# A change to a kernel

A Trainium2 kernel in Tile. Each change is traced through the code before it is run; then its result is given, and at the end why.

## The inputs

From the reference program:

~~~python
D_MODEL = 1024
BATCH = 1
SEQ = 512
DEPTH = 2
N_MIXERS = 3
POOL_WINDOWS = (2, 4, 8, 16)
POOL_GROUPS = len(POOL_WINDOWS)
POOL_GROUP_DIM = D_MODEL // POOL_GROUPS
SGU_CHUNK = 128
SGU_WIDTH = D_MODEL
SGU_HEAD_DIM = 128
SGU_HEADS = SGU_WIDTH // SGU_HEAD_DIM
MLA_HEADS = 16
MLA_Q_LORA = 256
MLA_KV_LORA = 128
MLA_NOPE = 128
MLA_ROPE = 64
MLA_V = 128
ROPE_THETA = 10000.0
Q_BLOCK = 128
D_FF = 4 * D_MODEL
RMS_EPS = 1e-6
LN_EPS = 1e-5
MAX_POS_OFFSET = 4096
N_POOL_LAYERS = len(range(0, DEPTH, N_MIXERS))
N_SGU_LAYERS = len(range(1, DEPTH, N_MIXERS))
N_MLA_LAYERS = len(range(2, DEPTH, N_MIXERS))
DEPTH_2 = 1
HEAD_DIM = 64
D_ATTN = D_MODEL // 2
D_RWKV = D_MODEL - D_ATTN
N_Q_HEADS = D_ATTN // HEAD_DIM
N_KV_HEADS = max(1, N_Q_HEADS // 4)
Q_PER_KV = N_Q_HEADS // N_KV_HEADS
D_KV = N_KV_HEADS * HEAD_DIM
WINDOW = 128
BLOCK = 128
N_BUCKETS = 32
MAX_DISTANCE = 128
N_RWKV_HEADS = D_RWKV // HEAD_DIM
LORA_DECAY = 64
LORA_ICLR = 64
LORA_GATE = 128
def setup_inputs(seed=0):
    out = dict(first_inputs(seed))
    for name, value in second_inputs(seed + 1).items():
        if name != "x":
            out[name + "_2"] = value
    return out
def setup_inputs(seed=0):
    import zlib
    import numpy as np
    out = dict(_drawn_inputs(seed))
    spreads = {}
    factors = {'sgu_ln_g': 2.818,
     'sgu_ln_b': 8.0,
     'norm_mix_post_2': 3.461,
     'norm_ffn_pre_2': 3.413,
     'norm_ffn_post_2': 4.987,
     'sinks_2': 8.0,
     'ln_x_g_2': 4.145,
     'ln_x_b_2': 4.465,
     'conv_b_2': 3.446}
    for name, (base, spread) in spreads.items():
        noise = np.random.default_rng([zlib.crc32(name.encode()), seed]).standard_normal(out[name].shape)
        drawn = base * np.exp(spread * noise) if base else spread * noise
        out[name] = __import__('jax').numpy.asarray(drawn.astype(out[name].dtype))
    for name, factor in factors.items():
        out[name] = (out[name] * factor).astype(out[name].dtype)
    return out
~~~

## The kernel

This version passes the check below. Parts that the changes do not touch are left out, as marked.

~~~python
import math
from contextlib import ExitStack, nullcontext
import concourse.bass as bass
import concourse.tile as tile
from concourse import mybir
F32 = mybir.dt.float32
R32 = mybir.dt.float32r
AF = mybir.ActivationFunctionType
ALU = mybir.AluOpType
AX = mybir.AxisListType
P = 128
T = 512
D = 1024
KD = D // P
HALVES = ((0, T // 2), (T // 2, T))
class Net:
    def __init__(self, tc, ctx, a):
# ... lines 18 to 22 left out
        self.wp = pool("wp", 3)
        self.pool = pool
    def name(self, s):
        self.n += 1
        return f"{s}_{self.n}"
    def psum_pool(self, **tags):
        self.tags = tags
        return self.tc.tile_pool(name=self.name("ps"), bufs=1, space=bass.MemoryType.PSUM)
    def psum(self, tag="mm", bufs=None):
        bufs = self.tags[tag]
        return self.ps.tile([P, T], F32, tag=tag, bufs=bufs, name=self.name("ps"))
    def xs(self, nm):
        return self.xp.tile([P, T], F32, tag="x", bufs=8, name=self.name(nm))
    def split(self, src, hi, lo, eng=None, pin=False):
        self.hi_ins = self.nc.scalar.activation(hi, src, AF.Copy)
        if pin:
            self.tc.keep_in_program_order(self.hi_ins)
        (eng or self.nc.vector).tensor_tensor(out=lo, in0=src, in1=hi.bitcast(F32), op=ALU.subtract)
    def load_w(self, src, a, b, eng=None, pin=False):
        nc = self.nc
        raw = self.wp.tile([P, a, b], F32, tag="raw", bufs=2, name=self.name("raw"))
        nc.sync.dma_start(out=raw, in_=src)
        hi = self.wp.tile([P, a, b], R32, tag="whi", name=self.name("whi"))
# ... lines 46 to 61 stand in the diff
        ins = mm(out, w[0], x[0], start=start, stop=False)
        if pin:
            pin(ins)
        mm(out, w[0], x[1], start=False, stop=False)
        mm(out, w[1], x[0], start=False, stop=stop)
    def by_halves(self, last, then, load=None, n=0, eng=None, at=()):
        units = []
        late = lambda: [load(j, self.nc.gpsimd, j > 1 or eng is not None) for j in range(1, n)]
        r0, r1 = HALVES[0]
        run(last(r0, r1))
        units.append(load(0, eng))
        steps = then(r0, r1)
        free, pin = lambda ins: ins, self.tc.keep_in_program_order
        self.pin_steps = pin if at else free
        if not at:
            run(steps)
            units += late()
        for i, _ in enumerate(last(*HALVES[1], pin if at else None)):
            if i in at:
                next(steps, None)
        if at:
            run(steps)
            units += late()
        self.pin_steps = free
        run(then(*HALVES[1]))
        return units
    def act_pair(self, pool, tag, n=T):
        hi = pool.tile([P, n], R32, tag=tag, name=self.name(tag + "h"))
        lo = pool.tile([P, n], R32, tag=tag, name=self.name(tag + "l"))
        return hi, lo
    def scr(self, n=T, tag="s"):
        return self.sp.tile([P, n], F32, tag=tag, name=self.name(tag))
    def setup(self):
        nc, a, cst = self.nc, self.a, self.cst
        self.ident = cst.tile([P, P], F32, name="ident")
# ... lines 97 to 104 left out
    def load_params(self, rows, key, eng):
        nc = self.nc
        n = sum(ap.shape[0] for _, ap in rows)
        raw = self.sp.tile([P, P], F32, tag="prm", bufs=1, name=f"prm_{key}")
        cols = self.cst.tile([P, n], F32, name=f"pc_{key}")
        at = 0
        where = {}
        for nm, ap in rows:
            eng.dma_start(out=raw[at : at + ap.shape[0], :], in_=ap)
            where[nm] = (at, ap.shape[0])
            at += ap.shape[0]
        ps = self.psum("sm")
        nc.tensor.transpose(ps[:, :n], raw[:n, :], self.ident[:n, :n])
        nc.vector.tensor_copy(cols, ps[:, :n])
        for nm, (o, k) in where.items():
            self.pc[nm] = cols[:, o : o + k]
    def colsum(self, ps, src, r0, r1):
        for b in range(r0 // P, r1 // P):
            self.nc.tensor.matmul(
                ps[:, b : b + 1], src[:, b * P - r0 : (b + 1) * P - r0], self.ones[:, 0:1], start=True, stop=True
# ... lines 125 to 134 left out
        ps = self.psum(tag)
# ... lines 136 to 141 left out
    def sqsum(self, tiles, r0, r1, new=None, eng=None):
        nc = self.nc
        new = new or (lambda: self.scr(r1 - r0))
        acc = new()
        for k, xk in enumerate(tiles):
            dst = acc if k == 0 else new()
# ... lines 148 to 151 left out
    def rms_steps(self, tiles, r0, r1, *how, tag="sm"):
# ... lines 153 to 156 left out
        st = self.psum("ad")
# ... lines 158 to 164 left out
    def ada_load(self, i, col, n, k0, pool, tag, bufs):
        kn = 2048 // n
        raw = pool.tile([P, kn, n], F32, tag=tag, bufs=bufs, name=self.name("ada"))
# ... lines 168 to 170 left out
    def ada_pe(self, ps, part):
        raw, k0, kn, n = part
# ... lines 173 to 175 left out
    def ada_dve(self, acc, part):
        nc = self.nc
        raw, k0, kn, n = part
# ... lines 179 to 186 left out
        ps = self.psum("sm")
        at, todo = 0, []
        for col, n, acc, rows in parts:
# ... lines 190 to 199 left out
    def ada_acc(self, n):
        return self.sp.tile([P, n], F32, tag="adaacc", bufs=3, name=self.name("adaacc"))
    def ada_chunk(self, i, chunk):
        for half in range(2):
# ... lines 204 to 216 left out
    def norm_split1(self, rb, xk, scale, shift, hk, r0=0, r1=T, before=None, last=True):
# ... lines 218 to 224 left out
        hi, lo = hk[0][:, r0:r1], hk[1][:, r0:r1]
# ... lines 226 to 234 left out
    def normer(self, tiles, scale, shift, rms=None):
# ... lines 236 to 246 left out
    def head(self, units, h, after=None):
        pss = [self.psum() for _ in range(2 * len(units))]
        for r0, r1 in HALVES:
# ... lines 250 to 275 left out
    def mlp(self, i, h, g2, extra=iter(()), head=None):
# ... lines 277 to 279 left out
        for g in range(9):
# ... lines 281 to 287 left out
            if pend is not None:
# ... lines 289 to 292 left out
                def put(m, ps, r0, r1):
                    x = self.x[m][:, r0:r1]
                    nc.vector.scalar_tensor_tensor(x, ps[:, 0 : r1 - r0], g2[:, m : m + 1], x, op0=ALU.mult, op1=ALU.add)
# ... lines 296 to 299 left out
    def w2_unit(self, w, g, u, split=True):
# ... lines 301 to 304 left out
    def down(self, pend, put, r0=0, r1=T, pin=None, last=False):
# ... lines 306 to 317 left out
    def first_layer(self):
        nc, a = self.nc, self.a
        with self.tc.tile_pool(name="adp", bufs=1) as adp:
# ... lines 321 to 335 left out
                r = adp.tile([P, T], F32, tag="row", bufs=2, name=self.name("row"))
# ... lines 337 to 343 left out
            rows = [
# ... lines 345 to 351 left out
            xt = [self.wp.tile([P, 2, D], F32, tag=t, bufs=n, name=f"xt{i}") for i, (t, n) in enumerate((("raw", 2), ("raw", 2), ("whi", 3)))]
# ... lines 353 to 362 left out
            xn = [self.wp.tile([P, 2, D], F32, tag="wlo", name=f"xn{i}") for i in range(3)]
# ... lines 364 to 380 left out
            pw = self.wp.tile([P, KD, 256], F32, tag="raw", bufs=2, name="pw")
# ... lines 382 to 397 left out
            pwh = self.wp.tile([P, KD, 256], R32, tag="whi", name="pwh")
            pwl = self.wp.tile([P, KD, 256], R32, tag="wlo", name="pwl")
# ... lines 400 to 427 left out
            w1, pss = [], []
            def part(u):
                if u < 3:
                    w1.append(self.w1_unit(0, u * 256, nc.gpsimd if u < 2 else None))
                cc, ch = 4 * D + u * 256, 3 * D + u * 256
# ... lines 433 to 441 left out
                    r = adp.tile([P, T], F32, tag="row", bufs=2, name=self.name("row"))
# ... lines 443 to 452 left out
            acc, st = self.sqsum(self.x, 0, T), self.psum()
# ... lines 454 to 471 left out
    def load_sgu_spatial(self):
        nc, a = self.nc, self.a
        hi = self.wsp.tile([P, KD, P], R32, name="wshi")
        lo = self.wsp.tile([P, KD, P], R32, name="wslo")
        for q in range(2):
            raw = self.scr().rearrange("p (h s) -> p h s", h=4)
# ... lines 478 to 492 left out
    def sgu_unit(self, q, c, *how):
        src = self.a["sgu_w_in"][0, q * T : (q + 1) * T, c : c + T]
        return self.load_w(src.rearrange("(k p) m -> p k m", p=P), 4, T, *how)
    def sgu(self, h, g1, w):
# ... lines 497 to 499 left out
        st = [self.sp.tile([P, 2, 6], F32, tag="bst", bufs=4, name=f"bst{n}") for n in range(4)]
        mv = self.sp.tile([P, 4, 2], F32, tag="bmv", bufs=1, name="bmv")
        for j in range(2):
# ... lines 503 to 505 left out
            pss = [self.psum() for _ in range(4)]
# ... lines 507 to 518 left out
        nm = self.sp.tile([P, 4], F32, tag="t", bufs=8, name="nm")
# ... lines 520 to 557 left out
        def put(m, ps, r0, r1):
            x = self.x[m][:, r0:r1]
            nc.vector.scalar_tensor_tensor(x, ps[:, 0 : r1 - r0], g1[:, m : m + 1], x, op0=ALU.mult, op1=ALU.add)
        return self.proj_add(a["sgu_w_out"][0], gated, put, SGU_FULL)
    def proj_w(self, w_ap, u):
        return w_ap[:, u * 256 : (u + 1) * 256].rearrange("(k p) m -> p k m", p=P)
    def proj_mm(self, *how, **kw):
        for _ in self.proj_steps(*how, **kw):
            pass
    def proj_steps(self, w, act, pss, r0, r1, k0, k1, pin=None, m0=0):
        for m, ps in enumerate(pss, m0):
# ... lines 569 to 574 left out
    def proj_add(self, w_ap, act, put, full, begun=None):
        load = lambda u: self.load_w(self.proj_w(w_ap, u), KD, 256)
        def unit(u, w, r0, r1, pin=None):
            pss = [self.psum(), self.psum()]
# ... lines 579 to 589 left out
        def rest(r0, r1, pin=None):
            for u, wu in zip(range(full, 4), w):
                if not (begun and wu is begun[0] and r0 == 0):
                    yield from unit(u, wu, r0, r1, pin)
        return rest
    def block2_normer(self):
# ... lines 596 to 602 left out
        def rms(tiles, r0, r1):
# ... lines 604 to 606 left out
            for k, xk in enumerate(tiles):
# ... lines 608 to 615 left out
            st = self.psum("ad")
            for j, ac in enumerate((acc, acf)):
                for b in range(nb):
                    pin(nc.tensor.matmul(
                        st[:, j * nb + b : j * nb + b + 1], ac[:, b * P : (b + 1) * P], self.ones[:, 0:1], start=True, stop=True))
            sm = self.sp.tile([P, 2, nb], F32, tag="m12", bufs=2, name=self.name("m12"))
            nc.vector.tensor_copy(sm.rearrange("p j b -> p (j b)"), st[:, 0 : 2 * nb])
            m2 = self.sp.tile([P, nb], F32, tag="t", bufs=8, name=self.name("m2"))
            nc.vector.scalar_tensor_tensor(m2, sm[:, 0], 1e-6, sm[:, 1], op0=ALU.mult, op1=ALU.add)
            rs2 = self.rstd_from(m2, self.eps12, 1.0 / D, nb)
            m1s.append(sm[:, 0])
# ... lines 627 to 644 left out
        add = None
# ... lines 646 to 650 left out
                pin(add())
            add = lambda x=x, t=t: nc.vector.tensor_tensor(out=x, in0=x, in1=t, op=ALU.add)
        pin(add())
    def as_(self):
        return self.sp.tile([P, T], F32, tag="s", bufs=8, name=self.name("as"))
    def g(self, nm, shape=None):
        return self.mp.tile(shape or [P, T], F32, tag="g", bufs=G_BUFS, name=self.name(nm))
    def ftile(self, src):
        return src
# ... lines 660 to 666 stand in the diff
            self.mc[nm] = t
        self.lw = self.g("lw")
        nc.sync.dma_start(out=self.lw[0:64, :], in_=a["w_decay_up_2"][0])
        nc.sync.dma_start(out=self.lw[64:128, :], in_=a["w_iclr_up_2"][0])
        self.wg = self.mcp.tile([P, T], F32, name="wg")
        nc.sync.dma_start(out=self.wg, in_=a["w_gate_up_2"][0])
        self.oka = self.mcp.tile([P, 4], F32, name="oka")
        nc.vector.tensor_scalar(self.oka, self.pc["k_a"], -1.0, 1.0, op0=ALU.mult, op1=ALU.add)
        self.sinkb = self.mcp.tile([P, 8], F32, name="sinkb")
# ... lines 676 to 684 left out
        ps = self.psum("sm")
# ... lines 686 to 689 left out
        nc.sync.dma_start(out=self.fd, in_=f[0:8, :].unsqueeze(1).to_broadcast([8, P, 384]))
    def proj_tile(self, w, m, h):
        ps = self.psum()
        s = slice(m * P, (m + 1) * P)
# ... lines 694 to 698 left out
    def mixer_tile(self, c, ps):
        nc = self.nc
        t = self.xs(f"p{c}_") if c < 4 else self.g(f"p{c}_")
        if c < 6:
            nc.scalar.copy(t, ps)
# ... lines 704 to 709 left out
    def mixer_first(self, pss):
        nc = self.nc
        self.om = self.mcp.tile([P, 14], F32, name="om")
        nc.vector.tensor_scalar(self.om, self.pc["rwkv_shift_mix"], -1.0, 1.0, op0=ALU.mult, op1=ALU.add)
        self.pt = {}
        for c, ps in zip((18, 19, 10, 11, 6, 7), pss):
# ... lines 716 to 719 left out
    def mixer_proj(self, h, finish):
        nc = self.nc
        pin = self.tc.keep_in_program_order
        def proj(c, w):
            ps = self.psum()
            s = slice(c % 2 * P, (c % 2 + 1) * P)
# ... lines 726 to 731 left out
        nc.gpsimd.memset(self.rst.rearrange("p (c t) -> p c t", t=CH)[:, :, 0:1], 0.0)
# ... lines 733 to 735 left out
        both = lambda gr, f: [f(pr[2 * gr + i]) for i in range(2)]
# ... lines 737 to 782 left out
        t = self.wp.tile([P, 2, 32, 32], F32, tag="whi", bufs=3, name="nt")
# ... lines 784 to 786 left out
        ps = self.psum()
# ... lines 788 to 800 left out
    def small_inverses(self):
# ... lines 802 to 804 left out
        prod = self.wp.tile([P, B * B], F32, tag="wlo", bufs=3, name="prod")
        nc.gpsimd.memset(Tv, 0.0)
        nc.gpsimd.memset(Tv.rearrange("p i c -> p (i c)")[:, 0 : B * B : B + 1], 1.0)
        for j in range(B - 1):
            m, n = B - 1 - j, j + 1
            p3 = prod[:, 0 : m * n].rearrange("p (i c) -> p i c", c=n)
            nc.vector.tensor_tensor(
                out=p3, in0=Tv[:, j, 0:n].unsqueeze(1).to_broadcast([P, m, n]),
                in1=N[:, j, n:B].unsqueeze(2).to_broadcast([P, m, n]), op=ALU.mult)
            nc.vector.tensor_tensor(out=Tv[:, n:B, 0:n], in0=Tv[:, n:B, 0:n], in1=p3, op=ALU.add)
        for h in range(8):
            j, e = h // 2, h % 2
            td = self.td[e]
            dst = bass.AP(td.tensor, td.offset + j * P + e * 64, [[TD_CHUNK // 2, 16], [T, 32], [1, 32]])
            nc.sync.dma_start(out=dst, in_=Tv[16 * h : 16 * h + 16])
    def attn_kv(self):
# ... lines 821 to 823 left out
        for kv in range(2):
            t = self.mcp.tile([P, 2, T], F32, name=f"kz{kv}")
# ... lines 826 to 828 left out
            self.kz.append(t)
        ps = self.psum()
        for n in range(4):
            nc.tensor.transpose(ps[:, n * P : (n + 1) * P], vt[:, n * P : (n + 1) * P], self.ident)
        self.vt = self.g("vt")
        nc.scalar.copy(self.vt, ps)
    def attention(self, hq, n):
        nc = self.nc
        if n == 0:
            self.bias = self.g("bias")
            for e in range(2):
                src = self.fd[2 * hq + e]
                src = bass.AP(src.tensor, src.offset + 127, [[383, P], [1, 256]])
                nc.sync.dma_start(out=self.bias[:, e * 256 : e * 256 + 256], in_=src)
# ... lines 843 to 846 left out
        lo = P if n == 0 else 0
        w = 256 - lo
        b3 = lambda t: t.rearrange("p (e k) -> p e k", e=2)[:, :, lo:256]
        ps = self.psum("at")
# ... lines 851 to 855 left out
        nm = self.sp.tile([P, 2], F32, tag="nm", bufs=3, name=self.name("nm"))
        sm = self.sp.tile([P, 2], F32, tag="sm", bufs=3, name=self.name("sm"))
        nc.vector.tensor_reduce(out=nm, in_=sc[:, :, 0 : w + 1], axis=AX.X, op=ALU.max, negate=True)
        for e in range(2):
            nc.scalar.activation(
                sc[:, e, 0 : w + 1], sc[:, e, 0 : w + 1], AF.Exp, bias=nm[:, e : e + 1], accum_out=sm[:, e : e + 1])
# ... lines 862 to 865 left out
    def attention_out(self, hq, n, sc):
        nc = self.nc
        kv, lo = hq // 2, P if n == 0 else 0
        b3 = lambda t: t.rearrange("p (e k) -> p e k", e=2)[:, :, lo:256]
        tps = self.psum("at")
        for e in range(2):
            for b in range(lo // P, 2):
                nc.tensor.transpose(
                    tps[:, e * 256 + b * P : e * 256 + (b + 1) * P], sc[:, e, b * P - lo : (b + 1) * P - lo], self.ident)
# ... lines 875 to 882 stand in the diff
                    pT[:, e * 256 + b * P : e * 256 + (b + 1) * P], start=b == lo // P, stop=b == 1)
        hi, lo_ = self.mixin[hq]
# ... lines 885 to 1014 stand in the diff
        b3 = lambda t, p=slice(0, P): t[p].unsqueeze(2).to_broadcast([t[p].shape[0], 4, CH])
        m, v = t("om"), t("ov")
        nc.vector.tensor_reduce(out=m, in_=o, axis=AX.X, op=ALU.add)
        nc.vector.scalar_tensor_tensor(o, b3(m), -1.0 / 64, o, op0=ALU.mult, op1=ALU.add)
        sq = self.scr(256).rearrange("p (j m) -> p j m", j=4)
        nc.scalar.activation(sq, o, AF.Square, scale=0.125)
        nc.vector.tensor_reduce(out=v, in_=sq, axis=AX.X, op=ALU.add)
        rs = t("ors")
        nc.gpsimd.tensor_scalar(v, v, 64e-5, None, op0=ALU.add)
        nc.gpsimd.tensor_tensor(out=rs, in0=v, in1=self.mhalf[:, 0:4], op=ALU.pow)
        ob = self.r_q
        for e in range(2):
            p = slice(e * 64, e * 64 + 64)
            nc.vector.tensor_tensor(out=ob[p, :, p], in0=o[p], in1=b3(rs, p), op=ALU.mult)
        ps = self.psum("nm")
        for j in range(4):
            nc.tensor.transpose(ps[:, j * P : (j + 1) * P], ob[:, j, :], self.ident)
        for e in range(2):
            p = slice(e * 64, e * 64 + 64)
            eng = nc.scalar.copy if e else nc.vector.tensor_copy
            eng(self.ot[p, :, c % 2 * CH : (c % 2 + 1) * CH], ps[p].rearrange("p (j m) -> p j m", j=4)[:, :, p])
    def rwkv_out(self, n):
        nc = self.nc
        ns = slice(n * P, (n + 1) * P)
        o = self.ot
        gps = self.psum("at" if n == 3 else "nm")
        for j in range(4):
            cs = slice(j * P, (j + 1) * P)
            nc.tensor.matmul(gps[:, cs], self.wg[:, cs], self.pt[19][:, ns], start=True, stop=True)
# ... lines 1044 to 1047 left out
        for j in range(4):
            hi, lo = self.mixin[4 + j]
            self.split(o[:, j, :], hi[:, ns], lo[:, ns])
    def mixer(self, h, c1, finish, close, w_out):
        nc = self.nc
        self.cd = self.dp.tile([5, 4, P, T], F32, name="cd")
        self.f_mid = self.mcp.tile([P, 4, NCH], F32, name="f_mid")
        self.f_car = self.mcp.tile([P, 4, NCH], F32, name="f_car")
        self.mhalf = self.mcp.tile([P, 16], F32, name="mhalf")
        nc.vector.memset(self.mhalf, -0.5)
        self.bonus = [None] * 4
        self.ad = self.dp.tile([8, 4 * AD_BLOCK], F32, name="ad")
        self.ot = self.mcp.tile([P, 4, P], F32, name="ot")
        self.mixer_consts(c1)
        self.mixer_proj(h, finish)
# ... lines 1063 to 1069 stand in the diff
        def block(n=1):
            for _ in range(n):
                b = next(todo, None)
                if b:
# ... lines 1074 to 1097 stand in the diff
                pin = self.tc.keep_in_program_order
                self.proj_mm(w[0], self.mixin, pss[0], 0, T, 0, 4, pin)
                self.proj_mm(w[1], self.mixin, pss[1][0:1], 0, T // 2, 0, KD, pin)
            self.rwkv_norm(c, o)
            if c == NCH - 1:
                w.append(self.load_w(self.proj_w(w_out, 2), KD, 256, nc.gpsimd, True))
                self.proj_mm(w[1], self.mixin, pss[1][1:], 0, T // 2, 0, KD, pin, m0=1)
            if c % 2:
                self.rwkv_out(c // 2)
            if c + 2 < NCH:
                loc[c + 2] = self.rwkv_local(c + 2)
        return w, pss
    def ffn2(self, h, head, out):
# ... lines 1111 to 1114 left out
        gr = self.hid.tile([P, 2, T], F32, tag="gr", bufs=1, name="gr")
        nc.sync.dma_start(out=gr.rearrange("p j m -> p (j m)"), in_=a["norm_ffn_post_2"][0].partition_broadcast(P))
# ... lines 1117 to 1124 left out
        def residual(n):
            for j in range(2):
                ps = self.psum("sm" if j else "ad")
                for k in range(4):
                    nc.tensor.transpose(ps[:, k * P : (k + 1) * P], self.x[j * 4 + k][:, n * P : (n + 1) * P], self.ident)
                nc.scalar.copy(xt[n][:, j, :], ps)
        def down(n, j, w2, hid):
            ps = self.psum()
            ns = slice(n * P, (n + 1) * P)
            for kk, (hi, lo) in enumerate(hid):
                w = w2[kk // 2]
                s = slice(j * T, (j + 1) * T)
                self.mm3(ps, (hi[:, ns], lo[:, ns]), (w[0][:, kk % 2, s], w[1][:, kk % 2, s]), kk == 0, kk == len(hid) - 1)
            return ps
        pend = None
        for g in range(9):
            if g < 8:
                hid = []
                for u in range(2):
# ... lines 1144 to 1146 left out
                    for m in range(2):
                        t = conv(product(m, wg), c + m)
                        nc.scalar.activation(t, t, AF.Gelu_apprx_tanh)
                        gate.append(t)
                    wv = None if head else self.ffn_unit(2 * u + 4 * g + 1)
                    for m in range(2):
# ... lines 1153 to 1155 left out
                        self.split(t, *hh)
                        hid.append(hh)
            if pend is not None:
                w2 = [self.w2_unit(a["w_ffn_down_2"][0], g - 1, u, False) for u in range(2)]
                for n in range(4):
                    if g == 2:
                        residual(n)
                    for j in range(2):
                        ps, to = down(n, j, w2, pend), f[n][:, j, :]
                        if g == 1:
                            nc.scalar.copy(to, ps)
# ... lines 1167 to 1187 left out
class Prep:
    def __init__(self, n, j):
        self.n, self.j = n, j
        self.cs = slice(j * P, (j + 1) * P)
# ... lines 1192 to 1195 left out
        for rows, bias in ((slice(0, 64), "w0"), (slice(64, 128), "a0")):
# ... lines 1197 to 1202 left out
    def decay(self):
        n, nc, j, sg = self.n, self.n.nc, self.j, self.sg
        v3 = lambda t: t.rearrange("p (c t) -> p c t", t=CH)
        L = n.scr()
        nc.vector.tensor_tensor_scan(L, n.rst, sg, 0.0, op0=ALU.mult, op1=ALU.add)
        lm = n.sp.tile([P, NCH], F32, tag="lm", bufs=2, name=n.name("lm"))
        nc.vector.tensor_copy(lm, v3(L)[:, :, MID])
        mid = n.f_mid[:, j, :]
        nc.scalar.activation(mid, lm, AF.Exp, scale=-DECAY)
        nc.vector.tensor_tensor(
            out=v3(L), in0=v3(L), in1=lm.unsqueeze(2).to_broadcast([P, NCH, CH]), op=ALU.subtract)
        nc.vector.tensor_tensor(out=sg, in0=L, in1=sg, op=ALU.subtract)
        eb = n.scr()
        nc.scalar.activation(sg, sg, AF.Exp, scale=-DECAY)
        nc.scalar.activation(eb, L, AF.Exp, scale=DECAY)
        nc.scalar.activation(L, L, AF.Exp, scale=-DECAY)
        self.er, self.eb, self.ea = L, eb, sg
        nc.vector.tensor_tensor(
            out=n.f_car[:, j, 0 : NCH - 1], in0=v3(L)[:, 0 : NCH - 1, CH - 1], in1=mid[:, 1:NCH], op=ALU.mult)
    def keys(self):
        n, nc, pc, j = self.n, self.n.nc, self.n.pc, self.j
        ps = n.psum()
        kk = n.g("kk")
        nc.vector.tensor_copy(
            kk.rearrange("p (n e m) -> p n e m", n=4, e=2), n.kn[:, j % 2].unsqueeze(3).to_broadcast([P, 4, 2, 64]))
        for b in range(4):
            ns = slice(b * P, (b + 1) * P)
            n.tc.keep_in_program_order(nc.tensor.transpose(ps[:, ns], kk[:, ns], n.ident))
        nc.vector.scalar_tensor_tensor(kk, n.pt[10 + j], pc["k_k"][:, j : j + 1], ps, op0=ALU.mult, op1=ALU.mult)
        at = self.ea
        nc.vector.scalar_tensor_tensor(at, kk, -1.0, at, op0=ALU.mult, op1=ALU.mult)
        nc.sync.dma_start(out=n.cd[0, j], in_=at)
        nc.vector.tensor_tensor(out=kk, in0=kk, in1=self.av, op=ALU.mult)
        nc.vector.tensor_tensor(out=kk, in0=kk, in1=self.eb, op=ALU.mult)
        nc.sync.dma_start(out=n.cd[2, j], in_=kk)
        self.at, self.bt = at, kk
    def scores(self):
        n, nc, j = self.n, self.n.nc, self.j
        for e in range(2):
            p = slice(e * 64, e * 64 + 64)
            ps = n.psum()
            for b in range(4):
                ns = slice(b * P, (b + 1) * P)
                n.tc.keep_in_program_order(nc.tensor.matmul(ps[:, ns], self.bt[p, ns], self.at[p, ns], start=True, stop=True))
            sc = n.ada_acc(T)
            nc.scalar.copy(sc, ps)
            h = 2 * j + e
            ad = n.ad[h]
            nc.sync.dma_start(
                out=bass.AP(ad.tensor, ad.offset, [[P, P], [AD_BLOCK, 4], [1, P]]),
                in_=sc.rearrange("p (n t) -> p n t", n=4))
            nc.sync.dma_start(
                out=n.nt[16 * h : 16 * h + 16], in_=bass.AP(ad.tensor, ad.offset, [[AD_BLOCK // 4, 16], [P, 32], [1, 32]]))
    def rest(self):
# ... lines 1257 to 1259 left out
        nc.sync.dma_start(out=n.cd[1, j], in_=self.er)
# ... lines 1261 to 1263 left out
        nc.sync.dma_start(out=n.cd[3, j], in_=eb)
        nc.vector.scalar_tensor_tensor(av, av, pc["r_k"][:, j : j + 1], r, op0=ALU.mult, op1=ALU.mult)
    def bonus(self):
        n, nc = self.n, self.n.nc
        ps = n.psum()
        n.tc.keep_in_program_order(nc.tensor.matmul(ps, n.mc["bd64"], self.av, start=True, stop=True))
        b = n.g("bonus")
        nc.scalar.copy(b, ps)
        n.bonus[self.j] = b
CN = {}
DVE_CHUNKS = (0, 5)
# ... lines 1275 to 1286 stand in the diff
TD_CHUNK = CH * T + 64
DECAY = math.exp(-0.5)
def run(steps):
    while True:
        try:
            next(steps)
        except StopIteration as e:
            return e.value
def make_consts():
    import numpy as np
    parts, at = [], 0
    def put(name, arr):
        nonlocal at
        full = np.zeros((P, arr.shape[1]), np.float32)
        full[: arr.shape[0]] = arr
        CN[name] = (at, at + arr.shape[1])
        at += arr.shape[1]
        parts.append(full)
    put("ident", np.eye(P))
    s_, t_ = np.arange(P)[:, None], np.arange(P)[None, :]
    band, band0 = [], []
    for win in (2, 4, 8, 16):
        near = (s_ <= t_) & (t_ < s_ + win)
        band.append((near / float(win) - (s_ == t_))[:, 16:])
        band0.append(near / np.minimum(t_ + 1.0, win) - (s_ == t_))
    put("band", np.concatenate(band, axis=1))
# ... lines 1313 to 1322 stand in the diff
    put("hsel", hs.reshape(P, 32))
    put("bd64", half)
    rel = 255 - np.arange(384)
    inside = (rel >= 0) & (rel < 128)
    nn = np.maximum(rel, 0)
    large = 16 + (np.log(np.maximum(nn, 1) / 16.0) / math.log(8.0) * 16).astype(np.int64)
    bucket = np.where(nn < 16, nn, np.minimum(large, 31))
    put("onehot", (np.arange(32)[:, None] == bucket[None, :]) & inside[None, :])
    put("winmask", np.tile(np.where(inside, 0.0, -1e30)[None, :], (8, 1)))
    return np.concatenate(parts, axis=1).astype(np.float32)
CONSTS = make_consts()
def build(tc, out, stop=99, **a):
    with ExitStack() as ctx:
# ... lines 1336 to 1338 left out
        n.hp = n.pool("hp", 16)
        n.pc = {}
        cps = ctx.enter_context(ExitStack())
        n.ps = cps.enter_context(n.psum_pool(mm=6, sm=1, ad=1))
# ... lines 1343 to 1348 left out
        with ExitStack() as c1:
            n.hid = c1.enter_context(tc.tile_pool(name="hid", bufs=24))
            with tc.tile_pool(name="wsp", bufs=1) as n.wsp:
                def extra():
                    rows = [
# ... lines 1354 to 1356 left out
                    rows += [(nm, a[nm + "_2"].rearrange("i (r p) -> (i r) p", p=P)) for nm in (
                        "norm_mix_pre", "norm_mix_post", "norm_ffn_pre", "norm_ffn_post", "rwkv_shift_mix",
                        "w0", "a0", "k_k", "k_a", "ln_x_g")]
                    rows.append(("r_k", a["r_k_2"].rearrange("i (r h) n -> (i r) (h n)", h=2)))
                    n.load_params(rows, "b", nc.gpsimd)
                    yield
                    for ch in (1, 0, 2):
                        yield from n.ada_chunk(1, ch)
                    n.load_sgu_spatial()
                    yield
                    dp0 = n.pool("dp0", space=bass.MemoryType.DRAM)
                    n.td_all = dp0.tile([2, NCH * TD_CHUNK], F32, name="td")
                    zt = n.scr()
                    nc.gpsimd.memset(zt, 0.0)
                    m = 2 * NCH * TD_CHUNK // P // 9
                    nc.sync.dma_start(
                        out=bass.AP(n.td_all.tensor, n.td_all.offset, [[9 * m, P], [m, 9], [1, m]]),
                        in_=zt[:, 0:m].unsqueeze(1).to_broadcast([P, 9, m]))
                    yield
                    for ch in (4, 3, 5):
                        yield from n.ada_chunk(1, ch)
# ... lines 1378 to 1389 left out
        with ExitStack() as c1:
            n.mcp = c1.enter_context(tc.tile_pool(name="mcp", bufs=1))
            n.mp = c1.enter_context(tc.tile_pool(name="mp", bufs=G_BUFS))
            n.dp = c1.enter_context(tc.tile_pool(name="dp", bufs=1, space=bass.MemoryType.DRAM))
            pss = n.head(units, h)
# ... lines 1395 to 1397 left out
            w_out = a["w_out_2"][0]
            with ExitStack() as c2:
                w, pss = n.mixer(h, c2, finish, cps.close, w_out)
                mix = [n.g("mix") for _ in range(4)] + [n.kz[j // 2][:, j % 2, :] for j in range(4)]
                put = lambda m, ps, r0, r1: nc.scalar.copy(mix[m][:, r0:r1], ps[:, 0 : r1 - r0])
# ... lines 1403 to 1411 left out
            rows = a["conv_w_2"][0].rearrange("j (r p) -> (j r) p", p=P)
# ... lines 1413 to 1423 left out
        with ExitStack() as c1:
            n.hid = c1.enter_context(tc.tile_pool(name="hid2", bufs=16))
# ... lines 1426 to 1453 left out
~~~

## The check

Each version is built for the chip and then run in the instruction-level simulator with its race detector on. The run must end, and the outputs must be finite and agree with the reference within bounds. A version can fail by a data race, a semaphore race, a deadlock, NaN or inf, wrong values, a read of memory that it has not written, or a refusal by the build. The simulator fills memory that was never written with NaN and refuses most reads of bytes that still belong to an earlier tile. Tile gives a tile its slot at its first write; tiles of one tag take their slots in the order in which the code first writes them, while other ready work may be reordered; a deadlock over slots is found when the kernel is built.

## Change 1, to the kernel above

~~~diff
--- before.py
+++ after.py
@@ -46,16 +46,14 @@
         lo = self.wp.tile([P, a, b], R32, tag="wlo", name=self.name("wlo"))
         self.split(raw, hi, lo, eng, pin)
         return hi, lo
-    def load_w4(self, src, tile, eng):
+    def load_w4(self, src):
+        raw = self.wp.tile([P, KD, 256], F32, tag="raw", bufs=2, name=self.name("raw"))
+        self.nc.sync.dma_start(out=raw, in_=src)
         hi = self.wp.tile([P, KD, 256], R32, tag="whi", name=self.name("whi"))
         lo = self.wp.tile([P, KD, 256], R32, tag="wlo", name=self.name("wlo"))
-        raws = []
-        for j in range(4):
-            raw = tile("raw").rearrange("p (k m) -> p k m", k=2)
-            self.nc.sync.dma_start(out=raw, in_=src[:, 2 * j : 2 * j + 2, :])
-            raws.append(raw)
-        for j in range(4):
-            self.split(raws[j], hi[:, 2 * j : 2 * j + 2, :], lo[:, 2 * j : 2 * j + 2, :], eng)
+        for j in range(0, KD, 2):
+            k = slice(j, j + 2)
+            self.split(raw[:, k, :], hi[:, k, :], lo[:, k, :])
         return hi, lo
     def mm3(self, out, w, x, start, stop, pin=None):
         mm = self.nc.tensor.matmul
@@ -660,7 +658,7 @@
     def mixer_consts(self, c1):
         nc, a = self.nc, self.a
         self.mc = {}
-        for nm in ("mask4", "lvl", "hsel", "bd64"):
+        for nm in ("mask2", "lvl", "hsel", "bd64"):
             c0, c1_ = CN[nm]
             t = self.mcp.tile([P, c1_ - c0], F32, name="c_" + nm)
             nc.sync.dma_start(out=t, in_=a["consts"][:, c0:c1_])
@@ -875,8 +873,8 @@
         pT = self.sp.tile([P, T], F32, tag="s", bufs=8, name=self.name("pT"))
         nc.scalar.copy(b3(pT), b3(tps))
         ops = self.psum("at")
-        for e in range(2):
-            for b in range(lo // P, 2):
+        for b in range(lo // P, 2):
+            for e in range(2):
                 m = n - 1 + b
                 nc.tensor.matmul(
                     ops[e * 64 : e * 64 + 64, 0:P], self.vt[:, m * P + kv * 64 : m * P + kv * 64 + 64],
@@ -885,130 +883,115 @@
         self.split(ops[:, 0:P], hi[:, n * P : (n + 1) * P], lo_[:, n * P : (n + 1) * P])
     def rings(self):
         nc = self.nc
-        w = lambda tag, nm, n: [
-            self.wp.tile([P, 2048], F32, tag=tag, bufs=n, name=f"{nm}{i}") for i in range(n)]
-        hi, lo, raw = w("whi", "rhi", 3), w("wlo", "rlo", 3), w("raw", "rraw", 2)
-        q = lambda t, i: t[:, i * 1024 : (i + 1) * 1024].rearrange("p (j k m) -> p j k m", j=4, k=2)
-        self.r_bb = [q(hi[1], 0), q(hi[1], 1)]
-        self.r_ba = [q(hi[i // 2 * 2], i % 2) for i in range(4)]
-        self.r_tm = [raw[i // 2][:, (i % 2) * 1024 : (i % 2 + 1) * 1024].rearrange("p (k j m) -> p k j m", k=2, j=4) for i in range(4)]
-        self.r_a = [lo[i].rearrange("p (j k m) -> p j k m", j=4, k=4) for i in (1, 2, 0)]
-        self.r_bv = [self.g(f"bv{i}", [P, 4, P]) for i in range(2)]
-        self.r_tv = [self.g(f"tv{i}", [P, 4, P]) for i in range(3)]
-        for t in (hi[1], hi[0], hi[2]):
-            nc.gpsimd.memset(t, 0.0)
-        h = [self.hp.tile([P, T], F32, tag="h", name=f"rh{i}") for i in range(13)]
-        j4 = lambda t: t.rearrange("p (j m) -> p j m", j=4)
-        k2 = lambda t: t.rearrange("p (k j m) -> p k j m", k=2, j=2)
-        self.r_t, self.r_x, self.r_u = [j4(t) for t in h[0:2]], j4(h[2]), [j4(t) for t in h[3:6]]
-        self.r_r = [k2(h[6]), k2(h[7])]
-        self.r_z = [[k2(h[8]), k2(h[9])], [k2(h[10]), k2(h[11])]]
-        self.r_q = j4(h[12])
+        hi, lo = [self.wp.tile([P, 4, T], F32, tag=t, bufs=3, name="r" + t) for t in ("whi", "wlo")]
+        h = [self.hp.tile([P, 4, P], F32, tag="h", name=f"rh{i}") for i in range(13)]
+        g = [self.g("rg", [P, 4, P]) for _ in range(4)]
+        flat = lambda t: t.rearrange("p j m -> p (j m)")
+        two = lambda t: [flat(t)[:, i * 256 : i * 256 + 256].rearrange("p (j m) -> p j m", j=4) for i in range(2)]
+        pair = lambda t, i: t[:, i * 2 : i * 2 + 2, :].rearrange("p i m -> p (i m)").rearrange("p (j k m) -> p j k m", j=4, k=2)
+        self.r_s, self.r_tv = h[0:2], h[2:4]
+        self.r_l = [pair(hi, 0), pair(hi, 1), pair(lo, 0)]
+        self.r_ab = [t.rearrange("p j (k m) -> p j k m", k=2) for t in h[4:7]]
+        self.r_bk, self.r_zv = h[7:10], h[10:13]
+        self.r_uv = [lo[:, 2].rearrange("p (j m) -> p j m", j=4), lo[:, 3].rearrange("p (j m) -> p j m", j=4), g[0]]
+        self.r_u = two(g[1]) + two(g[2])[0:1]
+        self.r_x = two(g[2])[1]
+        self.r_q = g[3]
+        nc.gpsimd.memset(self.r_q, 0.0)
+        self.r_r = [self.mcp.tile([P, 2, CH], F32, name=f"r1{i}") for i in range(2)]
         part = [self.hp.tile([P, T], R32, tag="h", name=f"rp{i}") for i in range(3)]
         part += [self.mp.tile([P, T], R32, tag="g", bufs=G_BUFS, name=f"rp{i}") for i in range(3, 8)]
         self.mixin[4:8] = [(part[2 * j], part[2 * j + 1]) for j in range(4)]
-        for t in [*self.r_bv, self.r_q]:
-            nc.gpsimd.memset(t, 0.0)
     def rwkv_local(self, c):
         nc = self.nc
-        ba, bb, bv = self.r_ba[c % 4], self.r_bb[c % 2], self.r_bv[c % 2]
+        S, TV, L, AB = self.r_s[c % 2], self.r_tv[c % 2], self.r_l[c % 3], self.r_ab[c % 3]
+        BK, ZV, UV = self.r_bk[c % 3], self.r_zv[c % 3], self.r_uv[c % 3]
         cs = slice(c * CH, (c + 1) * CH)
         for e in range(2):
-            p = slice(e * 64, e * 64 + 64)
-            es = slice(e * 64, e * 64 + 64)
-            for kind, dst in ((2, bb[p, :, 0, es]), (0, ba[p, :, 0, es]), (3, bb[p, :, 1, es]), (1, ba[p, :, 1, es]), (4, bv[p, :, es])):
+            p, q = HALF[e], HALF[1 - e]
+            for kind, dst in ((2, S[p, :, p]), (3, S[p, :, q]), (0, L[p, :, 0, p]), (1, L[p, :, 1, p]), (4, TV[p, :, q])):
                 nc.sync.dma_start(out=dst, in_=self.cd[kind, :, p, cs].rearrange("j p t -> p j t"))
-        A = self.r_a[c % 3]
-        ar = self.ada_acc(T).rearrange("p (j m t) -> p j m t", j=4, m=2)
-        for m in range(2):
-            nc.sync.dma_start(out=ar[:, :, m, :], in_=self.cd[m, :, :, cs].rearrange("j p t -> p j t"))
-        for j in range(4):
-            if j % 2 == 0:
-                ps = self.psum("lo")
-            for i in range(2):
-                at = (j % 2 * 2 + i) * P
-                nc.tensor.matmul(ps[:, at : at + P], bb[:, j, i, :], ar[:, j, :, :], start=True, stop=True)
-            half = ps[:, j % 2 * 256 : j % 2 * 256 + 256].rearrange("p (k t) -> p k t", k=4)
-            e2 = lambda t: t.rearrange("p k (e t) -> p k e t", e=2)
-            nc.vector.tensor_tensor(
-                out=e2(A[:, j]), in0=half.unsqueeze(2).to_broadcast([P, 4, 2, CH]),
-                in1=e2(self.mc["mask4"].rearrange("p (k m) -> p k m", k=4)), op=ALU.mult)
-        p3 = lambda t: t.rearrange("p (j m) -> p j m", j=4)
-        T32, X, U32 = self.r_t[c % 2], self.r_x, self.r_u[c % 3]
-        for e in range(2):
             td = self.td[e]
             nc.sync.dma_start(
-                out=T32[e * 64 : e * 64 + 64], in_=bass.AP(td.tensor, td.offset + c * TD_CHUNK, [[T, 64], [1, T]]))
+                out=TV[p, :, p], in_=bass.AP(td.tensor, td.offset + c * TD_CHUNK + e * CH, [[T, CH], [P, 4], [1, CH]]))
+        m2 = self.mc["mask2"].rearrange("p (m t) -> p m t", m=2)
+        pss = [self.psum("lo").rearrange("p (j m t) -> p j m t", j=4, m=2) for e in range(2)]
+        for j in range(4):
+            for e in range(2):
+                p = HALF[e]
+                nc.tensor.matmul(pss[e][:, j], S[p, j, :], L[p, j, :, p], start=True, stop=True)
+        for e in range(2):
+            p, q = HALF[e], HALF[1 - e]
+            b = lambda r: m2[r].unsqueeze(1).to_broadcast([CH, 4, 2, CH])
+            nc.vector.tensor_tensor(out=AB[p], in0=pss[e][p], in1=b(p), op=ALU.mult)
+            nc.vector.tensor_tensor(out=L[q, :, :, p], in0=pss[e][q], in1=b(q), op=ALU.mult)
+        X, U = self.r_x, self.r_u[c % 3]
+        p4 = lambda t: t.rearrange("p (j m) -> p j m", j=4)
         ps = self.psum("lo")
         for j in range(4):
-            nc.tensor.transpose(ps[:, j * P : (j + 1) * P], T32[:, j, :], self.ident)
-        nc.scalar.copy(U32, p3(ps))
+            nc.tensor.transpose(ps[:, j * P : (j + 1) * P], TV[:, j, :], self.ident)
+        for e in range(2):
+            p, q = HALF[e], HALF[1 - e]
+            nc.scalar.copy(U[p], p4(ps)[p, :, p])
+            nc.vector.tensor_copy(ZV[q, :, p], p4(ps)[q, :, p])
+            nc.scalar.copy(UV[q, :, p], p4(ps)[q, :, p])
+        c4 = lambda t: t[:, 0:256].rearrange("p (j m) -> p j m", j=4)
+        ps = c4(self.psum("lo"))
+        for j in range(4):
+            for p in HALF:
+                nc.tensor.matmul(ps[p, j], AB[p, j, 0], TV[p, j, p], start=True, stop=True)
+        nc.vector.tensor_tensor(out=X, in0=ps, in1=self.mc["lvl"].unsqueeze(1).to_broadcast([P, 4, CH]), op=ALU.mult)
+        ps = c4(self.psum("lo"))
+        for j in range(4):
+            for p in HALF:
+                nc.tensor.matmul(ps[p, j], X[p, j], U[p, j], start=True, stop=True)
+        nc.vector.tensor_tensor(out=U, in0=U, in1=ps, op=ALU.add)
         ps = self.psum("lo")
         for j in range(4):
-            nc.tensor.matmul(ps[:, j * P : (j + 1) * P], A[:, j, 0, :], T32[:, j, :], start=True, stop=True)
-        nc.vector.tensor_tensor(out=X, in0=p3(ps), in1=self.mc["lvl"].unsqueeze(1).to_broadcast([P, 4, P]), op=ALU.mult)
-        ps = self.psum("lo")
-        for j in range(4):
-            nc.tensor.matmul(ps[:, j * P : (j + 1) * P], X[:, j, :], U32[:, j, :], start=True, stop=True)
-        U = U32
-        nc.vector.tensor_tensor(out=U, in0=U32, in1=p3(ps), op=ALU.add)
-        tm = [self.r_tm[c % 4][:, 0], self.r_tm[c % 4][:, 1], self.r_tv[c % 3]]
-        for i in range(3):
-            ps = self.psum("lo")
-            for j in range(4):
-                nc.tensor.transpose(ps[:, j * P : (j + 1) * P], bv[:, j, :] if i == 2 else bb[:, j, i, :], self.ident)
-            nc.scalar.copy(tm[i], p3(ps))
-        return ba, tm, A, U
-    def rwkv_chain(self, c, loc, Z, gr, o):
-        nc = self.nc
-        ba, tm, A, U = loc
-        js = (2 * gr, 2 * gr + 1)
-        p3 = lambda t: t.rearrange("p (j m) -> p j m", j=2)
-        at = lambda ps, j: ps[:, (j % 2) * P : (j % 2 + 1) * P]
-        ps = self.psum("ch")
-        for j in js:
-            if Z is not None:
-                nc.tensor.matmul(at(ps, j), ba[:, j, 0, :], Z[:, j % 2, :], start=True, stop=False)
-            nc.tensor.matmul(at(ps, j), A[:, j, 2, :], tm[2][:, j, :], start=Z is None, stop=True)
-        r1ub = self.r_r[gr]
-        r1, ub = r1ub[:, 0], r1ub[:, 1]
-        nc.scalar.copy(r1, p3(ps[:, 0:256]))
+            nc.tensor.transpose(ps[:, j * P : (j + 1) * P], S[:, j, :], self.ident)
+        nc.scalar.copy(BK, p4(ps))
+        return L, AB, U, BK, ZV, UV
+    def rwkv_chain(self, c, loc, gr, o):
+        nc = self.nc
+        L, AB, U, BK, ZV, UV = loc
+        js = slice(2 * gr, 2 * gr + 2)
+        je = [(i, 2 * gr + i, e) for i in range(2) for e in range(2)]
+        new = lambda: self.psum("ch")[:, 0:P].rearrange("p (j m) -> p j m", j=2)
+        r1 = self.r_r[gr]
+        rows = lambda e: slice(0, P) if c else HALF[1 - e]
+        ps = new()
+        for i, j, e in je:
+            p, r = HALF[e], rows(e)
+            nc.tensor.matmul(ps[p, i], L[r, j, 0, p], ZV[r, j, p], start=True, stop=True)
+        nc.scalar.copy(r1, ps)
         yield
-        ps = self.psum("ch")
-        for j in js:
-            nc.tensor.matmul(at(ps, j), U[:, j, :], r1[:, j % 2, :], start=True, stop=True)
-        nc.scalar.copy(ub, p3(ps[:, 0:256]))
+        ps = new()
+        for i, j, e in je:
+            p = HALF[e]
+            nc.tensor.matmul(ps[p, i], U[p, j], r1[p, i], start=True, stop=True)
+        for p in HALF:
+            nc.scalar.copy(UV[p, js, p], ps[p])
         yield
-        Zn = None
         if c < NCH - 1:
-            ps = self.psum("ch")
-            for j in js:
-                nc.tensor.matmul(at(ps, j), tm[0][:, j, :], ub[:, j % 2, :], start=True, stop=False)
-                nc.tensor.matmul(at(ps, j), tm[1][:, j, :], tm[2][:, j, :], start=False, stop=True)
-            Zt = self.r_z[gr][c % 2]
-            Zn, zf = Zt[:, 0], Zt[:, 1]
-            fc = lambda j: self.f_car[:, j, c : c + 1]
-            if Z is None:
-                for j in js:
-                    nc.vector.tensor_scalar(Zn[:, j % 2, :], at(ps, j), fc(j), None, op0=ALU.mult)
-            else:
-                for j in js:
-                    nc.gpsimd.tensor_scalar(zf[:, j % 2, :], Z[:, j % 2, :], fc(j), None, op0=ALU.mult)
-                for j in js:
-                    nc.vector.scalar_tensor_tensor(
-                        Zn[:, j % 2, :], at(ps, j), fc(j), zf[:, j % 2, :], op0=ALU.mult, op1=ALU.add)
+            ps = new()
+            for i, j, e in je:
+                p = HALF[e]
+                nc.tensor.matmul(ps[p, i], BK[:, j, p], UV[:, j, p], start=True, stop=True)
+            zn = self.r_zv[(c + 1) % 3]
+            for p in HALF:
+                to, f = zn[p, js, p], self.f_car[p, js, c].unsqueeze(2).to_broadcast([CH, 2, CH])
+                if c:
+                    nc.vector.tensor_tensor(out=to, in0=ps[p], in1=ZV[p, js, p], op=ALU.add)
+                nc.vector.tensor_tensor(out=to, in0=to if c else ps[p], in1=f, op=ALU.mult)
         yield
-        ps = self.psum("ch")
-        for j in js:
-            if Z is not None:
-                nc.tensor.matmul(at(ps, j), ba[:, j, 1, :], Z[:, j % 2, :], start=True, stop=False)
-            nc.tensor.matmul(at(ps, j), A[:, j, 1, :], ub[:, j % 2, :], start=Z is None, stop=False)
-            nc.tensor.matmul(at(ps, j), A[:, j, 3, :], tm[2][:, j, :], start=False, stop=True)
-        for e in range(2):
-            p = slice(e * 64, e * 64 + 64)
-            eng = nc.scalar.copy if e else nc.vector.tensor_copy
-            eng(o[p, js[0] : js[0] + 2, :], p3(ps[:, 0:256])[p, :, e * 64 : e * 64 + 64])
-        return Zn
+        ps = new()
+        for j in (0, 1):
+            for e in range(2):
+                p, r, jj = HALF[e], rows(e), 2 * gr + j
+                nc.tensor.matmul(ps[p, j], L[r, jj, 1, p], ZV[r, jj, p], start=True, stop=False)
+            for p in HALF:
+                nc.tensor.matmul(ps[p, j], AB[p, 2 * gr + j, 1], UV[p, 2 * gr + j, p], start=False, stop=True)
+        nc.vector.tensor_copy(o[:, js, :], ps)
     def rwkv_norm(self, c, o):
         nc = self.nc
         t = lambda nm: self.sp.tile([P, 4], F32, tag="t", bufs=8, name=self.name(nm))
@@ -1063,7 +1046,6 @@
         close()
         self.mixin = [None] * 8
         self.ps = c1.enter_context(self.psum_pool(at=3, lo=2, ch=2, nm=1))
-        Z = [None, None]
         self.rings()
         blocks = [(hq, n) for hq in range(4) for n in range(4)]
         ahead, todo = [], iter(blocks)
@@ -1074,24 +1056,21 @@
                     ahead.append(self.attention(*b))
                 if len(ahead) > 1 or not b and ahead:
                     ahead.pop(0)()
-        def raw4():
-            raw = self.wp.tile([P, 4, T], F32, tag="raw", bufs=2, name="wraw")
-            it = iter(range(4))
-            return lambda nm: raw[:, next(it), :]
         block(AHEAD)
         loc = {0: self.rwkv_local(0), 1: self.rwkv_local(1)}
         for c in range(NCH):
             o = self.ada_acc(256).rearrange("p (j m) -> p j m", j=4)
-            steps = [self.rwkv_chain(c, loc[c], Z[gr], gr, o) for gr in range(2)]
+            steps = [self.rwkv_chain(c, loc[c], gr, o) for gr in range(2)]
             for _ in range(3):
                 for st in steps:
                     next(st)
                 if _ == 0:
                     block(PER[c * 2])
-            Z = [run(st) for st in steps]
+            for st in steps:
+                run(st)
             block(PER[c * 2 + 1])
             if c == NCH - 2:
-                w = [self.load_w4(self.proj_w(w_out, u), f, getattr(nc, W4) if W4 else None) for u, f in enumerate((raw4(), self.xs))]
+                w = [self.load_w4(self.proj_w(w_out, u)) for u in range(2)]
             if c == NCH - 1:
                 block(len(blocks))
                 pss = [[self.psum(t) for _ in range(2)] for t in ("lo", "at")]
@@ -1275,12 +1254,12 @@
 DVE_U = 3
 AHEAD = 4
 AT = ((0, 8, 14), (), (0, 8, 14), (0, 8, 14, 44))
-W4 = None
 PER = [1] * 16
 SGU_FULL, OUT_FULL = 2, 2
 XB = (0, 112, 224, 336, 384)
 G_BUFS = 26
 CH = 64
+HALF = (slice(0, CH), slice(CH, 2 * CH))
 NCH = T // CH
 MID = CH // 2 - 1
 AD_BLOCK = P * P + P
@@ -1313,10 +1292,9 @@
     put("band0", np.concatenate(band0, axis=1))
     i = np.arange(P)
     half = (i[:, None] // CH) == (i[None, :] // CH)
-    s_, t_ = i[:, None] % CH, i[None, :] % CH
-    strict, incl = half & (s_ < t_), half & (s_ <= t_)
-    put("mask4", np.concatenate([strict, incl, strict, incl], axis=1))
-    put("lvl", half & (s_ >= CH // 2) & (t_ < CH // 2))
+    s_, t_ = i[:, None] % CH, i[None, :CH]
+    put("mask2", np.concatenate([s_ < t_, s_ <= t_], axis=1))
+    put("lvl", (s_ >= CH // 2) & (t_ < CH // 2))
     hs = np.zeros((P, 4, 8))
     for j in range(4):
         hs[i, j, 2 * j + i // CH] = 1
~~~

### Trace

1. Hunks in order.
- `load_w4`: one "raw" tile [P,8,256], one DMA, four splits; tags raw, whi, wlo.
- `mixer_consts`: "mask4" becomes "mask2".
- `attention_out`: loops over `b` and `e` swapped; PSUM tile `ops`, tag "at".
- `rings`: one whi and one wlo tile [P,4,T], 13 "h" tiles, four "g" tiles, two `r_r` tiles in mcp; every memset except that of `r_q` is removed.
- `rwkv_local`: S, TV, L, AB, ZV, UV filled by 64-partition halves; PSUM tag "lo" (2 slots); K=64 matmuls.
- `rwkv_chain`: K=64 and K=128 matmuls into tag "ch" tiles; state moves into the `r_zv` ring.
- `mixer`: `Z` and `raw4` are removed; new `load_w4` call.
- Constants: `HALF`, "mask2" [128,128], "lvl" [128,64].

2. `attention_out`, n=1, lo=0. The order is (b0,e0,start), (b0,e1,start), (b1,e0,stop), (b1,e1,stop). Does the second `start` clear the first group's bits? The Trainium skill, page PSUM — Partial Sum Buffer, states that a first matmul clears bits over the bank only on the quadrants it writes. `ops[e * 64 : e * 64 + 64, 0:P]` is quadrants 0-1 for e=0 and 2-3 for e=1, so both sums stand. `self.vt[:, ...]` spans 128 rows, so one row tile serves all four matmuls.

3. Slots. whi has 3 slots. `hi` of `rings` is written at `rwkv_local(0)` and last read for L of chunk 7 (`r_l[1]`). At c=6 the two `load_w4` calls take slots two and three. At c=7 `load_w` needs a fourth, which is freed when chain 7 has finished with `hi`; chain 7 precedes it and needs no whi slot. wlo gives the same count: `lo` holds `r_uv[1]`, last read in chain 7. raw has 2 slots for two loads, and the third waits only on splits. "h" stays at 13+3=16. "g" goes from 2+3+5=10 to 4+5=9. No cycle forms among the printed tiles.

4. Written before read, with the memsets gone.
- S: `S[p, :, p]` (kind 2) and `S[p, :, q]` (kind 3) over e=0,1 cover all four blocks before the full transpose.
- TV: `TV[p, :, q]` from kind 4 and `TV[p, :, p]` from `td` cover it all. The `td` pattern reaches at most 63·512+3·128+64+63 = 32767 < `TD_CHUNK` = 32832.
- L: the diagonal blocks come from DMA. `L[q, :, :, p]` fills the off-diagonal blocks, disjoint from the matmul operand `L[p, j, :, p]`.
- ZV at c=0: `rows(e)` is `HALF[1 - e]`, the block written by `tensor_copy(ZV[q, :, p], ...)`. For c≥1 the diagonal comes from `zn[p, js, p]` of chain c-1.
- UV: `UV[q, :, p]` is written in local, and `UV[p, js, p]` is written before `BK[:, j, p], UV[:, j, p]` reads all 128 rows.
- `r_q` keeps its memset. AB, U and X are each written on both halves. No unwritten read appears.

5. Ring distance. Local c+2 is issued after chain c. With c=3, local 5 writes ZV slot 2, chain 3 reads slot 0 and writes slot 1, and chain 4 reads slot 1. At c=6 chain 6 writes slot 1, which local 7 filled off-diagonal. The three-deep rings never overwrite a live chunk. S and TV are dead once local ends.

6. Score matmuls. `pss = [self.psum("lo") ... for e in range(2)]` gives each e its own tile. `S[p, j, :]` starts at partition 0 for e=0 and 64 for e=1: two row tiles, two live tiles, two banks. The output `pss[e][:, j]` is 128 columns at j·128, inside one bank. Both tiles are released by the mask products, so the next "lo" tile gets a slot. This block is clean.

7. `matmul(ps[p, j], AB[p, j, 0], TV[p, j, p])`. p=0:64 is row tile 0 writing partitions 0-63; p=64:128 is row tile 64 writing partitions 64-127 of the same bank. Do they conflict? Row tile 0 always writes quadrants 0-1 and row tile 64 always writes quadrants 2-3, so no quadrant is shared. The collision measured for row tiles concerns one bank × quadrant; the quoted vendor wording is per bank, so a doubt stays. The loops `X[p, j], U[p, j]` and `U[p, j], r1[p, i]` have the same diagonal form. In chain 0, step one, `L[r, j, 0, p]` with r=`HALF[1 - e]` is anti-diagonal: row 64 into quadrants 0-1, row 0 into quadrants 2-3, again disjoint.

8. Final block of `rwkv_chain`, c=0, gr=0, j=0. All matmuls write one "ch" tile, hence one bank.
- e=0: operands at partitions 64-127, output partitions 0-63, columns 0-63, `start=True`.
- e=1: operands at 0-63, output 64-127.
- p=0:64: `AB[p, 0, 1], UV[p, 0, p]` at partitions 0-63, output 0-63, columns 0-63, `start=False`.
- p=64:128: operands at 64-127, output 64-127.

Matmuls one and three come from row tiles 64 and 0 and write the same bank, quadrants and columns; so do two and four. What orders them? All four are TensorE instructions, and Tile gives two TensorE instructions queue order only, with no semaphore. The Trainium skill, page TensorE: Matmul & The Clock Gate, states that matmuls start and end in program order, but that those on different row groups run at the same time, a few nanoseconds apart. The PSUM page states that different row tiles of one tiling mode writing one bank × quadrant collide, and that software has to keep them apart. Both matmuls are 64×64 tiles, so the mode is the same. No line separates them: `ps = new()` is called once before both loops. This is a bank conflict on every schedule, reached at chunk 0.

9. The same block for c=3 and c=7. `rows(e)` is `slice(0, P)`, so the first matmul uses all 128 rows and overlaps the rows of the K=64 matmul that follows. The pair of step 8 does not recur in that form. The bits hold: j=1's `start` clears j=0's bits only after j=0's group has closed, and the data stays for `tensor_copy(o[:, js, :], ps)`.

10. Legality. The vector ops take one PSUM input each. In `tensor_tensor(out=to, in0=to, in1=f)` both SBUF inputs start at `p`. `b(q)` matches `pss[e][q]`. GpSimd only does the `r_q` memset in SBUF. ScalarE and VectorE read one `ps` in the U/ZV/UV copies, a two-engine pair on one tile that Tile serializes. Every output starts at partition 0 or 64, and each matmul's two operands share a start partition. No printed operand forces a refusal.

11. Values. `pss[e][p]` is b against (a,r) and `pss[e][q]` is k against (a,r); "mask2" uses `i % CH`, so it serves both halves. Step one gives a·Z + (k·a)·v through the stacked L and ZV. The state is (ps + Z)·f, equal to the old ps·f + Z·f. The transposed TV puts kind-4 data of head e at `[q, :, p]`, as copied. "lvl" has 64 columns, matching X. The algebra agrees with the old form.

12. Weighing. Slots, coverage, accumulation bits and values close. The diagonal loops of step 7 share a bank but no quadrant, and remain a lesser doubt; they would fail in the same way, and earlier, in `rwkv_local(0)`. The pair of step 8 shares bank, quadrant and addresses across two row tiles with nothing but queue order between them. The forecast is a PSUM bank conflict reported as a data race, at the latest in the last block of `rwkv_chain` at chunk 0.

Verdict before the run: it fails with a data race (chance of passing: 30 in 100).

### Result

The version failed with a data race.

~~~text
PsumBankConflict: PSUM bank conflict (core 0): PE WRITE(ps_1389_8839) and the earlier PE WRITE(ps_1389_8839) both use PSUM bank 5, partitions 0-31, and nothing orders them: the earlier instruction is PE instruction #5329 and engine PE is only synchronized with PE instructions through #5317. PSUM collision: two Tensor Engine matmuls from different row tiles (stationary operands at SBUF partitions 64 and 0, tiling mode 64x64) write the same PSUM bank quadrant (partitions 0-63 and 0-63) without ordering. The PE array runs different row tiles of one tiling mode concurrently; on trn2 this is NRT error 1004 (PSUM_COLLISION) at 4 or more fp32 columns per matmul and silently wrong sums at 1-2 columns.
Prior Instruction I-8840 :  PE Matmult wait:S[DVE_49]>=1098 out=[dt.float32@ps_1389_8839_set:[[512, 64], [1, 64]]] in=[dt.float32@rh10_8527_set+32768:[[512, 64], [1, 64]], dt.float32@rwhi_8515_set+131200:[[2048, 64], [1, 64]]] start_tensor_calc=True stop_tensor_calc=False tile_size=(64, 64) tile_position=(64, 0) 
Current Instruction I-8842 :  PE Matmult out=[dt.float32@ps_1389_8839_set:[[512, 64], [1, 64]]] in=[dt.float32@rwlo_8516_set+1024:[[2048, 64], [1, 64]], dt.float32@rh4_8521_set+64:[[512, 64], [1, 64]]] start_tensor_calc=False stop_tensor_calc=True tile_size=(64, 64) tile_position=(0, 0) 
~~~

## Trying a fix

Step 8 found it: I-8840 (rows 64, `rwhi` and `rh10`, start) and I-8842 (rows 0, `rh4` and `rwlo`, stop) are the e=0 and p=0:64 matmuls of chunk 0's last block, into `ps_1389`. A zeroed state lets chunk 0 use all 128 rows too.

~~~diff
--- before.py
+++ after.py
@@ -899,4 +899,5 @@
         self.r_q = g[3]
         nc.gpsimd.memset(self.r_q, 0.0)
+        nc.gpsimd.memset(self.r_zv[0], 0.0)
         self.r_r = [self.mcp.tile([P, 2, CH], F32, name=f"r1{i}") for i in range(2)]
         part = [self.hp.tile([P, T], R32, tag="h", name=f"rp{i}") for i in range(3)]
@@ -959,9 +960,8 @@
         new = lambda: self.psum("ch")[:, 0:P].rearrange("p (j m) -> p j m", j=2)
         r1 = self.r_r[gr]
-        rows = lambda e: slice(0, P) if c else HALF[1 - e]
         ps = new()
         for i, j, e in je:
-            p, r = HALF[e], rows(e)
-            nc.tensor.matmul(ps[p, i], L[r, j, 0, p], ZV[r, j, p], start=True, stop=True)
+            p = HALF[e]
+            nc.tensor.matmul(ps[p, i], L[:, j, 0, p], ZV[:, j, p], start=True, stop=True)
         nc.scalar.copy(r1, ps)
         yield
@@ -988,6 +988,6 @@
         for j in (0, 1):
             for e in range(2):
-                p, r, jj = HALF[e], rows(e), 2 * gr + j
-                nc.tensor.matmul(ps[p, j], L[r, jj, 1, p], ZV[r, jj, p], start=True, stop=False)
+                p, jj = HALF[e], 2 * gr + j
+                nc.tensor.matmul(ps[p, j], L[:, jj, 1, p], ZV[:, jj, p], start=True, stop=False)
             for p in HALF:
                 nc.tensor.matmul(ps[p, j], AB[p, 2 * gr + j, 1], UV[p, 2 * gr + j, p], start=False, stop=True)
~~~

Chunk 0 now has the 128-row form of later chunks, so each quadrant meets one 64-row tile and full-height matmuls only. `L` is complete and the diagonal of `r_zv[0]` is zero, so the sums keep their values. The memset takes no new slot and precedes the off-diagonal copies. The main risk is the check's view of a 128-row matmul beside a 64-row one in one bank, which no run has reached, or a later hidden fault. Chance of passing: 77 in 100.

The patched version passed the check.

The run confirms that the reported collision is gone in the simulator; the patched version was not run on a chip. The patch cures the fault: in the last block no quadrant is written by two 64-row tiles. It gives up the half-height `L` and `ZV` matmuls of chunk 0 and adds a memset; the half-height matmuls on `U` and on `AB` and `UV` stay in every chunk. Step one's hunk was not needed for this pair, since its halves write disjoint quadrants, and no run tested it alone.

## Why change 1 failed

The rule is in the message and in the Trainium skill, page PSUM — Partial Sum Buffer: unordered matmuls from different row tiles of one tiling mode collide on one bank × quadrant. At 64 columns a chip would report error 1004. The earlier kernel used zero-padded 128-row operands here. The message judges per quadrant, the quoted vendor text per bank; the remaining diagonal loops meet only the first reading.

The trace in hindsight. Step 8 decided it and holds: "Matmuls one and three come from row tiles 64 and 0".

The doubt of step 7 is settled for the checker only: the diagonal loops were not reported in `rwkv_local(0)` and stand unchanged in the patched version. The claim of step 9, that a 128-row matmul followed by a K=64 one does not collide, is the form the patched version uses for every chunk; the pass says nothing about the chip. Step 3 counted slots from printed tiles only. Steps 4 and 11 rest on the binding of `self.td` and on the write of kind 4 into `self.cd`, which stand in left-out lines; the writes of the inverse blocks through `self.td` are printed in `small_inverses`.

To carry over. When 128-row matmuls are cut into 64-row halves, list for each PSUM tile every matmul's operand start partition and output quadrants, including special cases for the first trip. Two row tiles of one tiling mode that write the same bank and quadrant are not kept apart by queue order.
